# Transformer block with state-space branch, differential attention and mixture of experts

A Trainium2 kernel in Tile, and a series of changes to it. Each change is traced through the code, then its result is given.

The kernel projects the input with split high and low F32R products, runs a state-space branch from the `proj_u` results, and fills the gaps of that branch with the query and value projections. Attention then works over eight query tiles and four heads: PE forms the scores in PSUM, VectorE masks a block and takes the row maximum, and ScalarE exponentiates with a running sum. The two branches are mixed, normalised, routed and passed through 32 experts with gathered rows. Large SBUF buffers are numbered slots that `Slots` hands out and takes back, and `Area` packs named views into such slots. The framework derives the waits between engines and DMAs from the bytes that each instruction reads and writes.

## The inputs

The reference program's inputs, by name, type and shape:

~~~text
x: float32 [1, 1024, 1024]
w_in: float32 [1, 1024, 2048]
lam_q1: float32 [1, 64]
lam_k1: float32 [1, 64]
lam_q2: float32 [1, 64]
lam_k2: float32 [1, 64]
subln_g: float32 [1, 128]
ssm_a_re: float32 [1, 32, 64]
ssm_a_im: float32 [1, 32, 64]
ssm_log_dt: float32 [1, 32]
ssm_b_re: float32 [1, 32, 64, 16]
ssm_b_im: float32 [1, 32, 64, 16]
ssm_c_re: float32 [1, 32, 16, 64]
ssm_c_im: float32 [1, 32, 16, 64]
ssm_d: float32 [1, 32, 16]
w_glu: float32 [1, 512, 512]
b_glu: float32 [1, 512]
w_out: float32 [1, 1024, 1024]
ln1_g: float32 [1, 1024]
ln1_b: float32 [1, 1024]
w_router_group: float32 [1, 1024, 4]
w_router_expert: float32 [1, 1024, 32]
w_exp_gate: float32 [1, 32, 1024, 512]
w_exp_up: float32 [1, 32, 1024, 512]
w_exp_down: float32 [1, 32, 512, 1024]
ln2_g: float32 [1, 1024]
ln2_b: float32 [1, 1024]
~~~

## The kernel

This version passes the check below. Parts that the changes do not touch are left out, as marked.

~~~python
import math
from collections import deque
from contextlib import ExitStack
import concourse.bass as bass
import concourse.tile as tile
from concourse import mybir
from concourse.bass import ds
from concourse.masks import make_identity
from concourse._compat import with_exitstack
F32 = mybir.dt.float32
F32R = mybir.dt.float32r
BF16 = mybir.dt.bfloat16
I32 = mybir.dt.int32
AF = mybir.ActivationFunctionType
ALU = mybir.AluOpType
AX = mybir.AxisListType
P = 128
D = 1024
T = 1024
NT = T // P
KT = D // P
NH = 4
NG = 32
NE = 32
MAXOV = 15
LAM_INIT = 0.8 - 0.6 * math.exp(0.0)
ALPHA = 2.0 ** 0.25
EPS = 1e-5
NSLOT = 25
NONE = 4096
ORDERED = (mybir.EngineType.PE, mybir.EngineType.Activation, mybir.EngineType.DVE, mybir.EngineType.Pool,
           mybir.EngineType.SP)
STATS, MULS, ADDS, NGRP = 'VVVVVAVV', 'QQGGGVGQ', 'VVVVVVVV', 1
GB = 0
ASK, GLU, WO = (6, 12), (15, 16, 1, 20, 21, 1), (22, 24, 26, 30)
FILLS = [(ASK[0], ("ask", 2)), (ASK[1], ("ask", 3))]
for half in range(2):
    a, b, c = GLU[3 * half:3 * half + 3]
    FILLS += [(a, ("pre", half))] + [(int(b + c * k), ("glu", k, half)) for k in range(4)]
FILLS += [(u, ("wo", j)) for j, u in enumerate(WO)]
WPOS = 3
NPL = 3
NEARSPL = 0
NEARLY, NMX, NXT = 4, 3, 4
ORDER = (4, 5, 6, 7, 0, 1, 2, 3)
BATCH = {3: 4, 5: 2, 7: 2}
class Slots:
    def __init__(self):
        self.free, self.of, self.n = deque(), {}, 0
    def more(self, pool, n):
        self.free.extend((pool, self.n + j) for j in range(n))
        self.n += n
    def get(self, shape, dt, name):
        key = self.free.popleft()
        t = self.at(key, shape, dt, name)
        self.of[id(t)] = (key, t)
        return t
    def at(self, key, shape, dt, name):
        return key[0].tile(shape, dt, tag=f"slot{key[1]}", name=name)
    def take(self, n):
        return [self.free.popleft() for _ in range(n)]
    def back(self, keys):
        self.free.extend(keys)
    def put(self, *tiles):
        for t in tiles:
            k, _ = self.of.pop(id(t))
            self.free.append(k)
class Area:
    def __init__(self, sl, n, name, key=None):
        self.sl, self.key = sl, key
        self.tiles = [sl.get([P, 2048], F32, f"{name}{j}") if key is None else sl.at(key, [P, 2048], F32, name)
                      for j in range(n)]
        self.used, self.at, self.turn = [0] * n, {}, {}
    def get(self, name, shape, dt=F32, bufs=1, parts=P):
        if bufs > 1:
            self.turn[name] = (self.turn.get(name, -1) + 1) % bufs
            name = f"{name}:{self.turn[name]}"
        n = math.prod(shape) * mybir.dt.size(dt) // 4
        if name not in self.at:
            j = next(j for j, u in enumerate(self.used) if u + n <= 2048)
            self.at[name] = j, self.used[j], n
            self.used[j] += -(-n // 8) * 8
        j, first, most = self.at[name]
        assert n <= most, name
        v = self.tiles[j][:parts, first:first + n]
        if dt != F32:
            v = v.bitcast(dt)
        axes = "abcd"[:len(shape)]
        return v.rearrange(f"p ({' '.join(axes)}) -> p {' '.join(axes)}", **dict(zip(axes, shape)))
    def close(self):
        if self.key is None:
            self.sl.put(*self.tiles)
@with_exitstack
def tile_kernel(ctx: ExitStack, tc: tile.TileContext, I: dict, out: bass.AP, dbg=None):
    nc = tc.nc
    V, S, G, PE, SP = nc.vector, nc.scalar, nc.gpsimd, nc.tensor, nc.sync
    dbg = dbg or {}
    cp = ctx.enter_context(tc.tile_pool(name="const", bufs=1))
    dram = ctx.enter_context(tc.tile_pool(name="scratch", bufs=1, space=bass.MemoryType.DRAM))
    psum = ctx.enter_context(tc.tile_pool(name="psum", bufs=1, space=bass.MemoryType.PSUM, reuse_waits="tile"))
    turn = [0]
    big = ctx.enter_context(tc.tile_pool(name="big", bufs=1))
# ... lines 103 to 105 left out
    wts_, n_wt = (wa[:, 0], wa[:, 1], wb[:, 0], wb[:, 1]), [0]
    misc = Area(sl, 1, "misc")
    def bank(name, which=0):
        if which == 1:
            turn[0] ^= 1
            which = 2 + turn[0]
        return psum.tile([P, 512], F32, tag=f"bank{which}", name=name, bufs=1 if which else 2)
    def bank2(name):
        return psum.tile([P, 1024], F32, tag="bank_pair", name=name, bufs=2)
    def dump(name, t):
        if name in dbg:
            SP.dma_start(dbg[name], t)
    h_dram = dram.tile([T, D], F32, name="h_dram")
    moe_dram = dram.tile([2 * T, D], F32, name="moe_dram")
    u_dram = dram.tile([4, P, 8, P], F32, name="u_dram")
    ident = cp.tile([P, P], F32, name="ident")
    make_identity(nc, ident)
    S.copy(cp.tile([P, 1], F32, name="warm"), ident[:, 0:1])
    def sub(out_, a, b, eng=V):
        eng.tensor_tensor(out=out_, in0=a, in1=b, op=ALU.subtract)
    def mul(out_, a, b, eng=V):
        eng.tensor_tensor(out=out_, in0=a, in1=b, op=ALU.mult)
    def add(out_, a, b, eng=V):
        return eng.tensor_tensor(out=out_, in0=a, in1=b, op=ALU.add)
    def stt(out_, a, s, b, op0, op1):
        return V.scalar_tensor_tensor(out=out_, in0=a, scalar=s, in1=b, op0=op0, op1=op1)
    def ts(out_, a, s1, op0, s2=None, op1=None, eng=V):
        if op1 is None:
            return eng.tensor_scalar(out=out_, in0=a, scalar1=s1, scalar2=None, op0=op0)
        else:
            return eng.tensor_scalar(out=out_, in0=a, scalar1=s1, scalar2=s2, op0=op0, op1=op1)
    def split(hi, lo, raw, eng=V):
        S.copy(hi, raw)
        sub(lo, raw, hi.bitcast(F32), eng)
    HALVES = (slice(0, 512), slice(512, D))
    x2 = I["x"][0]
    PQ = {'S': S, 'G': G, 'P': SP}['S']
    w_in = I["w_in"][0]
    xh = [sl.get([P, 2, T], F32R, f"xh{k2}") for k2 in range(4)]
    xl = [sl.get([P, 2, T], F32R, f"xl{k2}") for k2 in range(4)]
    xraw = [sl.get([P, 2, D], F32, f"xr{t2}") for t2 in range(4)]
    wraw = {}
    def load_w(ct):
        r = misc.get("wr", [KT, P])
        SP.dma_start(r, w_in[:, ct * P:(ct + 1) * P].rearrange("(k p) n -> p k n", p=P))
        wraw[ct] = r
    tmpp = Area(sl, 4, "ssmt")
    a_in = tmpp.get("a_in", [4, 64], parts=NG)
    ea = tmpp.get("ea", [NG + 2])
    lamv = tmpp.get("lamv", [4, 64])
    G.dma_start(ea[:, 0:NG], I["ssm_log_dt"][0].partition_broadcast(P))
    for j in range(2):
        S.dma_start(a_in[:, j, :], I["ssm_a_re"][0])
        S.dma_start(a_in[:, 2 + j, :], I["ssm_a_im"][0])
    for j, nm in enumerate(("lam_q1", "lam_k1", "lam_q2", "lam_k2")):
        G.dma_start(lamv[:, j, :], I[nm][0].partition_broadcast(P))
    for t_ in range(NT):
        SP.dma_start(xraw[t_ // 2][:, t_ % 2, :], x2[t_ * P:(t_ + 1) * P, :])
        if t_ == WPOS:
            load_w(12)
    def turn_x(half):
        hs = slice(half * 512, half * 512 + 512)
        for kt in range(KT):
            b_ = bank(f"xT{kt}_{half}", kt % 2)
            for q in range(4):
                t_ = 4 * half + q
                PE.transpose(b_[:, q * P:(q + 1) * P], xraw[t_ // 2][:, t_ % 2, kt * P:(kt + 1) * P], ident)
            split(xh[kt // 2][:, kt % 2, hs], xl[kt // 2][:, kt % 2, hs], b_)
    def split_w(ct):
        if ct not in wraw:
            load_w(ct)
        raw = wraw.pop(ct)
        wts = []
        for k4 in range(2):
            wt = wts_[n_wt[0] % 4]
            n_wt[0] += 1
            split(wt[:, 0], wt[:, 1], raw[:, 4 * k4:4 * k4 + 4, :])
            wts.append(wt)
        return wts
    def proj(ct):
# ... lines 186 to 190 left out
        def products(kt, halves):
            h_, l_ = xh[kt // 2][:, kt % 2, :], xl[kt // 2][:, kt % 2, :]
            for n, (w_, x_) in enumerate(((0, h_), (0, l_), (1, h_))):
                for hs in halves:
                    PE.matmul(o[:, hs], wt[kt // 4][:, w_, kt % 4, :], x_[:, hs],
                              start=(kt == 0 and n == 0), stop=(kt == KT - 1 and n == 2))
# ... lines 197 to 203 left out
    def proj_u(c4):
        o = proj(12 + c4)
        ut = sl.get([P, 8, P], F32, f"ut{c4}")
        for half in range(2):
            S.copy(ut[:, :, half * 64:half * 64 + 64],
                   o[:, half * 512:half * 512 + 512].rearrange("p (b s) -> p s b", s=8))
        SP.dma_start(u_dram[c4], ut)
        sl.put(ut)
        if c4 % 2 == 0:
            UTs[c4 // 2] = sl.get([P, 2, 8, P], F32, f"UT{c4}")
        UT = UTs[c4 // 2][:, c4 % 2, :, :]
        for s_ in range(8):
            tau = 7 - s_
            SP.dma_start(UT[16 * tau:16 * tau + 16],
                         u_dram[c4].rearrange("(g c) s b -> s c g b", c=16)[s_])
    UTs, zT, qr, vv = {}, {}, {}, {}
    proj_u(0)
    load_w(13)
    spp = Area(sl, 2, "ssmp")
    B1 = sl.get([P, 4, 512], F32, "B1")
    b1, b2, b3, b4 = (B1[:, j, :].rearrange("p (g c) -> p g c", c=16) for j in range(4))
    SP.dma_start(b1[0:64], I["ssm_b_re"][0].rearrange("g p c -> p g c"))
    SP.dma_start(b1[64:P], I["ssm_b_im"][0].rearrange("g p c -> p g c"))
    SP.dma_start(b2[0:64], I["ssm_b_im"][0].rearrange("g p c -> p g c"))
    SP.dma_start(b2[64:P], I["ssm_b_re"][0].rearrange("g p c -> p g c"))
    cin = sl.get([P, 2, 4, 2, 64], F32, "cin")
    for v, pair in enumerate((("ssm_c_re", "ssm_c_im"), ("ssm_c_im", "ssm_c_re"))):
        for j, nm in enumerate(pair):
            SP.dma_start(cin[:, v, :, j, :], I[nm][0].rearrange("(t g) c p -> (g c) t p", t=4))
    n_tmp = [0]
    KEPT = ("mag", "LR", "LI")
    def small(n, name=None, keep=False, shape=None, dt=F32):
        n_tmp[0] += 1
        if keep:
            if name in KEPT:
                return cp.tile([P, n] if shape is None else shape, dt, name=name)
            return tmpp.get(name, [n] if shape is None else shape[1:], dt)
        return tmpp.get(f"tmp{n}_{n_tmp[0] % 40}", [n], dt)
    MAGIC = 12582912.0
    def vexp(x, n, name):
        a = small(n)
        ts(a, x, 89.0, ALU.min, -104.0, ALU.max)
        t0 = small(n)
        ts(t0, a, 1.4426950408889634, ALU.mult, MAGIC, ALU.add)
# ... lines 248 to 267 left out
        sub(k2, k, k1)
        e = small(n, name, keep=True)
        for kk, src, dst in ((k1, p1, p1), (k2, p1, e)):
            f = small(n)
            ts(f, kk, 127.0, ALU.add, 8388608.0, ALU.mult)
            fi = small(n, dt=I32)
            V.tensor_copy(fi, f)
            mul(dst, src, fi.bitcast(F32))
        return e
    def vsincos(x, n, name):
# ... lines 278 to 292 left out
        stt(s1, s0, 8.3321608736e-3, z, ALU.add, ALU.mult)
        s2 = small(n)
        stt(s2, s1, -1.6666654611e-1, z, ALU.add, ALU.mult)
        sn = small(n)
        stt(sn, s2, 1.0, rb, ALU.add, ALU.mult)
        c0 = small(n)
        ts(c0, z, 2.443315711809948e-5, ALU.mult)
        c1 = small(n)
        stt(c1, c0, -1.388731625493765e-3, z, ALU.add, ALU.mult)
        c2 = small(n)
        stt(c2, c1, 4.166664568298827e-2, z, ALU.add, ALU.mult)
# ... lines 304 to 315 left out
        A_ = small(n)
        ts(A_, am, -1.0, ALU.mult, 1.0, ALU.add)
        b0 = small(n)
        ts(b0, am, -1.0, ALU.mult, 2.0, ALU.add)
        B_ = small(n)
        mul(B_, b0, m)
        u0, u1 = small(n), small(n)
        so, co = small(n, name + "s", keep=True), small(n, name + "c", keep=True)
        mul(u0, sn, A_)
        mul(u1, cn, B_)
        add(so, u0, u1)
        u2, u3 = small(n), small(n)
        mul(u2, cn, A_)
        mul(u3, sn, B_)
        sub(co, u2, u3)
        return so, co
    lamp = tmpp.get("lamp", [2, 64])
    mul(lamp, lamv[:, 0::2, :], lamv[:, 1::2, :])
    V.tensor_reduce(out=ea[:, NG:NG + 2], in_=lamp, axis=AX.X, op=ALU.add)
    pa = bank("pa")
    for j in range(2):
        PE.transpose(pa[:, j * NG:(j + 1) * NG], a_in[:, 2 * j:2 * j + 2, :].rearrange("g a p -> g (a p)"),
                     ident[:NG, :NG])
    aa = small(2 * NG, "aa", keep=True)
    V.tensor_copy(aa, pa[:, 0:2 * NG])
    are, aim = aa[:, 0:NG], aa[:, NG:2 * NG]
    eo = vexp(ea, NG + 2, "eo")
    dt_ = eo[:, 0:NG]
    nlam = cp.tile([P, 1], F32, name="nlam")
    sub(nlam, eo[:, NG + 1:NG + 2], eo[:, NG:NG + 1])
    ts(nlam, nlam, LAM_INIT, ALU.subtract)
    em = small(2 * NG, "em", keep=True)
    mul(em[:, 0:NG], are, dt_)
    ts(em[:, NG:2 * NG], em[:, 0:NG], 8.0, ALU.mult)
    mag = vexp(em, 2 * NG, "mag")
    th = small(2 * NG, "th", keep=True)
    mul(th[:, 0:NG], aim, dt_)
    ts(th[:, NG:2 * NG], th[:, 0:NG], 8.0, ALU.mult)
    sn, cs = vsincos(th, 2 * NG, "sc")
    r8 = mag[:, NG:2 * NG]
    LR = small(0, "LR", keep=True, shape=[P, 9, NG])
    LI = small(0, "LI", keep=True, shape=[P, 9, NG])
# ... lines 358 to 361 left out
    for n in (1, 2, 4):
        br = LR[:, n:n + 1, :].broadcast_to([P, n, NG])
        bi = LI[:, n:n + 1, :].broadcast_to([P, n, NG])
        ta = small(0, "pwa", keep=True, shape=[P, 4, NG])
        tb = small(0, "pwb", keep=True, shape=[P, 4, NG])
        mul(ta[:, :n, :], LR[:, 1:n + 1, :], br)
        mul(tb[:, :n, :], LI[:, 1:n + 1, :], bi)
        sub(LR[:, n + 1:2 * n + 1, :], ta[:, :n, :], tb[:, :n, :])
        ta = small(0, "pwa", keep=True, shape=[P, 4, NG])
        tb = small(0, "pwb", keep=True, shape=[P, 4, NG])
        mul(ta[:, :n, :], LR[:, 1:n + 1, :], bi)
        mul(tb[:, :n, :], LI[:, 1:n + 1, :], br)
        add(LI[:, n + 1:2 * n + 1, :], ta[:, :n, :], tb[:, :n, :])
    den, d2, rden = small(NG), small(NG), small(NG, "rden", keep=True)
    mul(den, are, are)
    mul(d2, aim, aim)
# ... lines 378 to 381 left out
    CR, CI = small(NG, "CR", keep=True), small(NG, "CI", keep=True)
# ... lines 383 to 391 left out
    UC = small(0, "UC", keep=True, shape=[P, 7, NG])
    US = small(0, "US", keep=True, shape=[P, 7, NG])
    V.tensor_copy(UC[:, 0, :], cs[:, NG:2 * NG])
    V.tensor_copy(US[0:64, 0, :], sn[0:64, NG:2 * NG])
    ts(US[64:P, 0, :], sn[64:P, NG:2 * NG], -1.0, ALU.mult)
    for j in range(6):
        f0, f1 = small(NG), small(NG)
        mul(f0, UC[:, j, :], UC[:, j, :])
        mul(f1, US[:, j, :], US[:, j, :])
        sub(UC[:, j + 1, :], f0, f1)
        stt(US[:, j + 1, :], UC[:, j, :], 2.0, US[:, j, :], ALU.mult, ALU.mult)
    def bigp(name, shape):
        return spp.get(name, shape[1:])
    BB1 = bigp("BB1", [P, NG, 16])
    BB2 = bigp("BB2", [P, NG, 16])
    proj_u(1)
    ts(b2[0:64], b2[0:64], -1.0, ALU.mult)
    CRb = CR.unsqueeze(2).broadcast_to([P, NG, 16])
    CIb = CI.unsqueeze(2).broadcast_to([P, NG, 16])
    mul(b3, b1, CRb)
    mul(b4, b2, CIb)
    add(BB1, b3, b4)
    mul(b3, b2, CRb)
    mul(b4, b1, CIb)
    sub(BB2, b3, b4)
    sl.put(B1)
    CA = bigp("CA", [P, NG, 16])
    CB = bigp("CB", [P, NG, 16])
    proj_u(2)
    for v, dst in ((0, CA), (1, CB)):
        pc = bank(f"pc{v}")
        for t_ in range(4):
            PE.transpose(pc[:, t_ * P:(t_ + 1) * P], cin[:, v, t_, :, :].rearrange("p a n -> p (a n)"), ident)
        d_ = dst.rearrange("p g c -> p (g c)")
        if v == 0:
            S.copy(d_[0:64], pc[0:64])
            S.mul(d_[64:P], pc[64:P], -1.0)
        else:
            S.mul(d_, pc, -1.0)
    sl.put(cin)
    def phases(n, first, name):
        c_, s_ = bigp(name + "c", [P, NG, n]), bigp(name + "s", [P, NG, n])
        V.memset(c_[:, :, 0:1], 1.0)
        V.memset(s_[:, :, 0:1], 0.0)
        m, j = 1, first
        while m < n:
            cb = UC[:, j, :].unsqueeze(2).broadcast_to([P, NG, m])
            sb = US[:, j, :].unsqueeze(2).broadcast_to([P, NG, m])
            fa = tmpp.get("pha", [NG, 8])
            fb = tmpp.get("phb", [NG, 8])
            mul(fa[:, :, :m], c_[:, :, :m], cb)
            mul(fb[:, :, :m], s_[:, :, :m], sb)
            sub(c_[:, :, m:2 * m], fa[:, :, :m], fb[:, :, :m])
            fa = tmpp.get("pha", [NG, 8])
            fb = tmpp.get("phb", [NG, 8])
            mul(fa[:, :, :m], s_[:, :, :m], cb)
            mul(fb[:, :, :m], c_[:, :, :m], sb)
            add(s_[:, :, m:2 * m], fa[:, :, :m], fb[:, :, :m])
            m, j = 2 * m, j + 1
        return c_, s_
    cL, sL = phases(16, 0, "pl")
    cH, sH = phases(8, 4, "ph")
    dump("LR", LR)
    dump("LI", LI)
    dump("BB1", BB1)
    dump("CB", CB)
    dump("nlam", nlam)
    proj_u(3)
    tmpp.close()
    areas = [Area(sl, 1, f"ssm{j}") for j in range(5)] + [misc]
    where = {"X": 0, "tb": 0, "tv": 0, "Ks": 0, "Dd": 0, "Wm0": 1, "M0": 1, "C0": 1, "Sn0": 1, "Tm": 2, "H": 2, "Gs": 2,
             "Wm1": 3, "M1": 3, "C1": 3, "Sn1": 3, "r1": 4, "r2": 4, "vT": 4, "z2": 5}
    def wk(name, shape, bufs=1):
        return areas[where[name]].get(name, shape[1:], bufs=bufs, parts=shape[0])
    Tms = [wk("Tm", [P, 8, 4, 16], 2) for j in range(2)]
    for j in range(2):
        G.memset(Tms[j], 0.0)
    H = wk("H", [P, 4, P])
    G.memset(H[:, :, 0:1], 0.0)
    def ssm_prepare(u):
        gs = slice(4 * u, 4 * u + 4)
        def power(pw, first):
            return pw[:, first:first + 8, gs].rearrange("p k g -> p g k").unsqueeze(3).broadcast_to([P, 4, 8, 16])
        def per_c(b_):
            return b_[:, gs, :].unsqueeze(2).broadcast_to([P, 4, 8, 16])
        def combine(o, a1, b1_, a2, b2_, op, eng, name):
            t_ = wk(name, [P, 4, 8, 16])
            mul(o, a1, b1_, eng)
            mul(t_, a2, b2_, eng)
            op(o, o, t_, eng)
        X = wk("X", [P, 4, 8, 16])
# ... lines 483 to 493 left out
        Dd = wk("Dd", [16, 4, 16])
        SP.dma_start(Dd, I["ssm_d"][0, gs].partition_broadcast(16))
        mul(Dd, Dd, ident[0:16, 0:16].unsqueeze(1).broadcast_to([16, 4, 16]))
        add(Ks[0:16, :], Ks[0:16, :], Dd.rearrange("p g c -> p (g c)"))
# ... lines 498 to 500 left out
        M = wk(f"M{u % 2}", [P, 4, 8, 16])
        combine(M, per_c(CA), power(LR, 1), per_c(CB), power(LI, 1), add, G, "tb")
        def low(a_):
            return a_[:, gs, :].unsqueeze(2).broadcast_to([P, 4, 8, 16])
        def high(a_):
            return a_[:, gs, :].unsqueeze(3).broadcast_to([P, 4, 8, 16])
        C = wk(f"C{u % 2}", [P, 4, 8, 16])
# ... lines 508 to 511 left out
    def ssm_unit(u, UT, z2, made):
# ... lines 513 to 535 left out
        for g in range(4):
            o = py.rearrange("p (t g c) -> p t g c", g=4, c=16)[:, :, g, :]
            PE.matmul(o, UT[:, uo + g, :], Tm[:, :, g, :], start=True, stop=False)
            PE.matmul(o, H[:, g, :], M[:, g, :, :].rearrange("p t c -> p (t c)"), start=False, stop=True)
        y2 = wk("r1", [P, 512])
        k0 = math.sqrt(2.0 / math.pi)
# ... lines 542 to 547 left out
    def ssm_pair(c4, fill):
        z2 = wk("z2", [P, 8, P])
        if c4 % 2 == 0:
            zT[c4 // 2] = sl.get([P, 2, T], F32, f"zT{c4 // 2}")
        UT = UTs[c4 // 2][:, c4 % 2, :, :]
        for u in (2 * c4, 2 * c4 + 1):
            if u + 1 < NG // 4:
                made[u + 1] = ssm_prepare(u + 1)
# ... lines 556 to 561 left out
            fill(u)
        if c4 % 2 == 1:
            sl.put(UTs.pop(c4 // 2))
        for tq in range(2):
            pz = bank(f"zt{c4}{tq}", tq)
            for t_ in range(4):
                PE.transpose(pz[:, t_ * P:(t_ + 1) * P], z2[:, 4 * tq + t_, :], ident)
            S.mul(zT[c4 // 2][:, c4 % 2, :].rearrange("p (b t) -> p t b", t=8)[:, 4 * tq:4 * tq + 4, :],
                  pz.rearrange("p (t b) -> p t b", t=4), 0.5)
    def proj_q(h):
        o = proj(h)
        if h % 2 == 0:
            qr[h // 2] = sl.get([P, 2, T], F32, f"qr{h // 2}")
        S.mul(qr[h // 2][:, h % 2, :], o, 0.125)
    def proj_v(h):
# ... lines 577 to 582 left out
        for half in range(2):
            b_ = bank(f"v{h}_{half}")
            for q in range(4):
                tk = slice(512 * half + q * P, 512 * half + q * P + P)
                PE.transpose(b_[:, q * P:(q + 1) * P], vT[:, tk], ident)
            S.copy(vv[half][:, :, h * P:(h + 1) * P], b_.rearrange("p (t e) -> p t e", t=4))
    kk = {}
    def proj_k(h):
        o = proj(4 + h)
        t_ = sl.get([P, 2, T], F32R, f"kk{h}")
        S.copy(t_[0:64, 0, :], o[0:64, :])
        S.copy(t_[0:64, 1, :], o[64:P, :])
        sub(t_[64:P, 0, :], o[0:64, :], t_[0:64, 0, :].bitcast(F32))
        sub(t_[64:P, 1, :], o[64:P, :], t_[0:64, 1, :].bitcast(F32))
        kk[h] = t_
    fills = [(proj_q, 0), (proj_q, 1), (proj_q, 2), (proj_q, 3), (proj_v, 0), (proj_v, 1), (proj_v, 2), (proj_v, 3)]
    made[0] = ssm_prepare(0)
    for c4 in range(4):
        ssm_pair(c4, lambda u: fills[u][0](fills[u][1]))
    dump("zT0", zT[0])
    dump("zT1", zT[1])
    for a_ in areas[2:5]:
        a_.close()
    bg = cp.tile([P, 4], F32, name="bg")
    PQ.dma_start(bg, I["b_glu"][0].rearrange("(c p) -> p c", p=P), allow_slow_non_contiguous=True)
    ts(bg, bg, 0.5, ALU.mult)
    gl_ = {}
# ... lines 610 to 622 left out
    def glu(ct, half):
        (wgh, wgl), (zh, zl) = gl_["w"], gl_["z"]
        hs = slice(half * 512, half * 512 + 512)
        o = bank(f"glu{ct}_{half}")
        for kt in range(4):
            for n, (w_, x_) in enumerate(((wgh, zh), (wgh, zl), (wgl, zh))):
                PE.matmul(o, w_[:, kt, ct * P:(ct + 1) * P], x_[:, kt, :],
                          start=(kt == 0 and n == 0), stop=(kt == 3 and n == 2))
        sg = gl_["raw"][:, ct, :]
        S.activation(sg, o, AF.Tanh, bias=bg[:, ct:ct + 1], scale=0.5)
        ts(sg, sg, 0.5, ALU.mult, 0.5, ALU.add, eng=G)
        z_ = zT[ct // 2][:, ct % 2, hs]
        mul(z_, z_, sg)
        if ct == 3:
            sl.put(zh, zl)
            if half == 1:
                sl.put(wgh, wgl, gl_["raw"])
    mhalf = cp.tile([P, 4], F32, name="mhalf")
    G.memset(mhalf, -0.5)
    gcol = cp.tile([P, 1], F32, name="gcol")
    PQ.dma_start(gcol, I["subln_g"][0].rearrange("(p o) -> p o", o=1), allow_slow_non_contiguous=True)
    ts(gcol, gcol, 1.0 - LAM_INIT, ALU.mult)
    aoT = {}
    def sm(name, n, bufs=4):
        return cp.tile([P, n], F32, tag=name, name=name, bufs=bufs)
    def queries(h):
        hi, lo = sl.get([P, 2, T], F32R, f"qh{h}"), sl.get([P, 2, T], F32R, f"ql{h}")
        src = qr[h // 2][:, h % 2, :]
        for c in range(2):
            a, b = slice(64 * c, 64 * c + 64), slice(64 - 64 * c, P - 64 * c)
            S.copy(hi[a, c, :], src[a])
            sub(lo[a, c, :], src[a], hi[a, c, :].bitcast(F32), G)
            G.dma_start(hi[b, c, :], hi[a, c, :])
            G.dma_start(lo[b, c, :], lo[a, c, :])
        if h % 2 == 1:
            sl.put(qr.pop(h // 2))
        return hi, lo
    def scores(h, i, qd, L, j):
        n = P * (i + 1)
        tk = slice(i * P, (i + 1) * P)
        p_ = sl.get([P, 2, T], F32, f"p{h}_{i}")
        nm = sm("nm", 2)
        def products(s_, c):
            for c0 in range(0, n, 512):
                w = min(512, n - c0)
                PE.matmul(s_[:, c0:c0 + w], qd[0][:, c, tk], kk[h][:, c, c0:c0 + w], start=True, stop=False)
                PE.matmul(s_[:, c0:c0 + w], qd[1][:, c, tk], kk[h][:, c, c0:c0 + w], start=False, stop=True)
        def weights(s_, c):
            S.activation(p_[:, c, 0:n], s_[:, 0:n], AF.Exp, bias=nm[:, c:c + 1], accum_out=L[:, j, c:c + 1])
        if n <= 512:
            s2 = bank2(f"s{h}_{i}").rearrange("p (c n) -> p c n", c=2)
            for c in range(2):
                products(s2[:, c, :], c)
            V.memset(s2[0:64, :, n - 64:n], -1e30)
            V.tensor_reduce(out=nm, in_=s2[:, :, 0:n], axis=AX.X, op=ALU.max, negate=True)
            for c in range(2):
                weights(s2[:, c, :], c)
        else:
            for c in range(2):
                s_ = bank2(f"s{h}_{i}_{c}")
                products(s_, c)
                V.memset(s_[0:64, n - 64:n], -1e30)
                V.tensor_reduce(out=nm[:, c:c + 1], in_=s_[:, 0:n], axis=AX.X, op=ALU.max, negate=True)
                weights(s_, c)
        return p_
    def weigh(h, i, p_, L, RL, j, po):
        n = P * (i + 1)
        V.reciprocal(RL[:, j, :], L[:, j, :])
        rho = sm("rho", 1)
        stt(rho, L[:, j, 0:1], nlam, RL[:, j, 1:2], ALU.mult, ALU.mult)
        stt(p_[:, 0, 0:n], p_[:, 1, 0:n], rho, p_[:, 0, 0:n], ALU.mult, ALU.add)
        aT = half.get("aT", [8, P], bufs=2)
        for k0 in range(0, i + 1, 4):
            k1 = min(k0 + 4, i + 1)
            b_ = bank(f"at{h}_{i}_{k0}")
            for k in range(k0, k1):
                PE.transpose(b_[:, (k - k0) * P:(k - k0 + 1) * P], p_[:, 0, k * P:(k + 1) * P], ident)
# ... lines 700 to 718 left out
        def finish():
            b_ = bank(f"ot{h}_{g}")
            for j in range(4):
                PE.transpose(b_[:, j * P:(j + 1) * P], sq[:, 1, j * P:(j + 1) * P], ident)
            S.mul(aoT[g][:, h, :], b_, gcol)
        return finish
    proj_k(0)
    qd = {0: queries(0)}
    proj_k(1)
    qd[1] = queries(1)
    proj_k(2)
    proj_k(3)
    sl.put(*xh, *xl, wa, wb)
    misc.close()
    half = Area(sl, 2, "half")
    units = [x for i in range(NT) for x in ((0, NT - 1 - i), (1, i))]
    units += [(h, i) for i in range(NT - 1, -1, -1) for h in (2, 3)]
    grp, live = {}, {}
    starts, ends = {}, {}
    def start(u):
        h, i = units[u]
        if i // 4 not in aoT:
            aoT[i // 4] = sl.get([P, NH, 512], F32, f"aoT{i // 4}")
        if (h, i // 4) not in grp:
            grp[h, i // 4] = (sm("L", 8, 4).rearrange("p (j c) -> p j c", c=2),
                              sm("RL", 8, 4).rearrange("p (j c) -> p j c", c=2), bank(f"po{h}_{i}", 1))
        live[u] = scores(h, i, qd[h], grp[h, i // 4][0], i % 4)
        starts[h] = starts.get(h, 0) + 1
        if starts[h] == NT:
            sl.put(*qd.pop(h), kk.pop(h))
    woh, wol = [], []
    def ask(h):
        qd[h] = queries(h)
    def wo_part(j):
        raw = sl.get([P, 2, D], F32, f"wo_raw{j}")
        SP.dma_start(raw, I["w_out"][0][j * 256:(j + 1) * 256, :].rearrange("(k p) n -> p k n", p=P))
        a, b = sl.get([P, 2, D], F32R, f"woh{j}"), sl.get([P, 2, D], F32R, f"wol{j}")
        for m in range(2):
            split(a[:, m, :], b[:, m, :], raw[:, m, :], G)
        sl.put(raw)
        woh.append(a)
        wol.append(b)
# ... lines 761 to 763 left out
    LEAD, LATE = 2, 3
    late = {}
    for u in range(LEAD):
        start(u)
    for u, (h, i) in enumerate(units):
        if u + LEAD < len(units):
            start(u + LEAD)
# ... lines 771 to 784 left out
    lnb = sl.get([P, 2, D], F32, "lnb")
    SP.dma_start(lnb[:, 0, :], I["ln1_g"][0].partition_broadcast(P))
    SP.dma_start(lnb[:, 1, :], I["ln1_b"][0].partition_broadcast(P))
    LG = cp.tile([P, NT, 36], F32, name="LG")
    def layernorm(t_, w_, o_, gb, quick=False):
        st = sm("st", 12, 2)
        for j, hs in enumerate(HALVES):
            V.bn_stats(out=st[:, 6 * j:6 * j + 6], in_=t_[:, hs])
        mv = sm("mv", 2, 2)
# ... lines 794 to 806 left out
        return add(o_, w_, gb[:, 1, :]), power
    rp = Area(sl, 2, "route")
    def rtile(name, shape, dt=F32, bufs=1):
        return rp.get(name, shape, dt, bufs)
    def bc(a, axis, shape):
        return a.unsqueeze(axis).broadcast_to([P, *shape])
# ... lines 813 to 815 left out
    iof = cp.tile([P, P], F32, name="iof")
# ... lines 817 to 819 left out
    vals = cp.tile([P, 2, NT, 3], F32, name="vals")
# ... lines 821 to 828 left out
    one = cp.tile([P, P], BF16, name="one")
    G.memset(one, 1.0)
    flat = [a_.rearrange("p k g -> p (k g)").bitcast(BF16) for a_ in (LR, LI)]
    O = flat[0][:, 0:2 * NT * NE].rearrange("p (k t e) -> p k t e", k=2, t=NT)
    A = rtile("A", [NT, NE], BF16)
    Sx = flat[1][:, 0:(NT + 1) * NE].rearrange("p (t e) -> p t e", e=NE)
    V.memset(Sx[:, 0, :], 0.0)
    rk = cp.tile([P, 2, NT], F32, name="rk")
    table = rtile("table", [3 * NE])
    V.memset(table, 0.0)
    idx = cp.tile([P, 2, NE], I32, name="idx")
    WT = cp.tile([P, NE], F32, name="WT")
    first = cp.tile([P, NE], F32, name="first")
    def route(i0, n, eng):
# ... lines 843 to 869 left out
        elx = rtile("elx", [n, 8], bufs=2)
        stt(elx, oh1, -1e30, el, ALU.mult, ALU.add)
        m2, oh2 = first_max(elx, 8, "b")
        e2 = rtile("e2", [n], bufs=2)
        sub(e2, m2, m1, eng)
        S.activation(e2, e2, AF.Exp)
        for k, oo in enumerate((oh1, oh2)):
            mul(O[:, k, ti, :].rearrange("p t (g j) -> p t g j", g=4), bc(goh, 3, [n, 4, 8]), bc(oo, 2, [n, 4, 8]))
        add(A[:, ti, :], O[:, 0, ti, :], O[:, 1, ti, :])
        pr = bank(f"rank{i0}", 3)[:, 0:n * NE]
        PE.matmul(pr, tri, A[:, ti, :].rearrange("p t e -> p (t e)"), start=True, stop=False)
        for i in range(i0, i0 + n):
            add(Sx[:, i + 1, :], Sx[:, i, :], A[:, i, :], eng)
        PE.matmul(pr, one, Sx[:, ti, :].rearrange("p t e -> p (t e)"), start=False, stop=True)
        gsum = rtile("gsum", [n], bufs=2)
        V.tensor_reduce(out=gsum, in_=ge, axis=AX.X, op=ALU.add)
# ... lines 886 to 909 left out
    mxs = sl.take(NMX)
    xa, ha = Area(sl, NXT // 2, "xa"), Area(sl, 1, "ha")
    early = sl.take(len(sl.free))
    for pos, i in enumerate(ORDER):
        tk = slice(i * P, (i + 1) * P)
        xt = xa.get("xt", [D], bufs=NXT)
        SP.dma_start(xt, x2[tk, :])
        mx = sl.at(mxs[pos % NMX], [P, 2, KT, P], F32R, f"mx{i}")
        ao, q = aoT[i // 4], slice(P * (i % 4), P * (i % 4) + P)
        for j, src in enumerate((ao[:, 0:2, q], ao[:, 2:4, q], zT[0][:, :, tk], zT[1][:, :, tk])):
            split(mx[:, 0, 2 * j:2 * j + 2, :], mx[:, 1, 2 * j:2 * j + 2, :], src)
        quick = pos == NT - 1
        o = [bank2(f"mix{i}")] if not quick else [bank2(f"mix{i}{hs.start}") for hs in HALVES]
        def mix(hs, kt, n, m_, w_):
            PE.matmul(o[-(hs.start > 0)][:, hs], mx[:, m_, kt, :], (woh, wol)[w_][kt // 2][:, kt % 2, hs],
                      start=(kt == 0 and n == 0), stop=(kt == KT - 1 and n == 2))
        passes = [(kt, n, m_, w_) for kt in range(KT) for n, (m_, w_) in enumerate(((0, 0), (0, 1), (1, 0)))]
        for hs, p_ in ((hs, p_) for hs in HALVES for p_ in passes) if quick else ((hs, p_) for p_ in passes for hs in HALVES):
            mix(hs, *p_)
# ... lines 929 to 933 left out
        normed, power = layernorm(xt, xt, xt, lnb, quick)
        SP.dma_start(h_dram[tk, :], xt)
        hT = ha.get("hT", [KT, P], bufs=2)
        for hf in range(2):
# ... lines 938 to 958 left out
    NRAW, NSPL, NXG = 12, 3, 5
    NLENT = 3
# ... lines 961 to 967 left out
    def gx(e):
        return gxs[e % NXG // 2][:, e % NXG % 2, :]
    def deep(n):
        if NSPL <= n < NSPL + NLENT:
            return lent[n - NSPL], NRAW + NLENT
        return raw_ring[(n if n < NSPL else n - NLENT) % NRAW], NRAW + (NLENT if n < NRAW + NSPL + NLENT else 0)
# ... lines 974 to 976 left out
    def gather(dst, ix):
        return G.indirect_dma_start(out=dst, out_offset=None, in_=h_dram[:, :],
                             in_offset=bass.IndirectOffsetOnAxis(ap=ix, axis=0),
                             bounds_check=T - 1, oob_is_err=False)
    def scatter(src, ix):
        G.indirect_dma_start(out=moe_dram[:, :], out_offset=bass.IndirectOffsetOnAxis(ap=ix, axis=0),
                             in_=src, in_offset=None, bounds_check=2 * T - 1, oob_is_err=False)
    order = []
    for e in range(NE):
# ... lines 986 to 991 left out
    def rows(a, kt):
        return a[:, 512 * (kt // 4) + kt % 4:512 * (kt // 4) + 512:4]
    def places(a, kt):
        return a[:, 256 * (kt // 2) + kt % 2:256 * (kt // 2) + 256:2]
# ... lines 996 to 1011 left out
    def split_next():
# ... lines 1013 to 1026 left out
        st_["split"] += 1
    def tokens(e, parts=1):
        g_ = gx(e)
        b_ = bank2(f"xT{e}")
        xT[e] = t_ = xes[e % 2]
        n = KT // parts
        for k0 in range(0, KT, n):
            for kt in range(k0, k0 + n):
                PE.transpose(b_[:, kt * P:(kt + 1) * P], rows(g_, kt), ident)
            split(t_[:, 0, k0:k0 + n], t_[:, 1, k0:k0 + n], b_[:, k0 * P:(k0 + n) * P].rearrange("p (k q) -> p k q", q=P))
    def gate(e):
        S.activation(hd[:, 0, :], acc.pop((e, "g")), AF.Silu)
    def gated(e):
        mul(hd[:, 1, :], acc.pop((e, "u")), hd[:, 0, :])
    def turn_hidden(e):
        b_ = bank(f"hT{e}", 1)
        for kt in range(4):
            PE.transpose(b_[:, kt * P:(kt + 1) * P], places(hd[:, 1, :], kt), ident)
        t_ = hes[e % 2]
        split(t_[:, 0], t_[:, 1], b_.rearrange("p (k q) -> p k q", k=4))
        hid[e] = t_
    def product(e, m):
        a, b = hls.pop((e, m))
        j = int(m[1])
        if m[0] == "d":
# ... lines 1052 to 1054 left out
            for k in range(2):
                kt = 2 * j + k
                passes = list(enumerate(((0, a), (0, b), (1, a))))
                for hs, (n, (x_, w_)) in ([(hs, p_) for hs in HALVES for p_ in passes] if e == NE - 1 else
                                          [(hs, p_) for p_ in passes for hs in HALVES]):
                    PE.matmul(y[:, hs], hid[e][:, x_, kt, :], w_[:, k, hs],
                              start=(kt == 0 and n == 0), stop=(kt == 3 and n == 2))
        else:
# ... lines 1063 to 1065 left out
            for k in range(4):
                kt = 4 * j + k
                for n, (x_, w_) in enumerate(((0, a), (0, b), (1, a))):
                    PE.matmul(o, xT[e][:, x_, kt, :], w_[:, k, :],
                              start=(kt == 0 and n == 0), stop=(kt == KT - 1 and n == 2))
    def result(e):
        y = acc.pop((e, "y"))
        yo = yos[:, e % 2, :]
        for hs in HALVES if e == NE - 1 else (slice(0, D),):
            S.mul(yo[:, hs], y[:, hs], WT[:, e:e + 1])
            stt(yo[:, hs], gx(e)[:, hs], first[:, e:e + 1], yo[:, hs], ALU.mult, ALU.add)
        scatter(yo, idx[:, 1, e:e + 1])
        if e + NXG < NE:
            gather(gx(e + NXG), idx[:, 0, e + NXG:e + NXG + 1])
    over = {}
    def overflow_blocks(key):
        op = over["area"] = Area(sl, 1, "over", key)
        def rtile(name, shape):
            return op.get(f"{name}{shape}", shape)
# ... lines 1085 to 1105 left out
        meta = cp.tile([P, 1 + MAXOV], I32, name="meta")
        V.tensor_copy(meta, metaf)
        return meta, m128, ovs
    def overflow_places(m128, ovs):
        def rtile(name, shape):
            return over["area"].get(f"{name}{shape}", shape)
# ... lines 1112 to 1121 left out
        place = cp.tile([P, 2, NT], F32, name="place")
        stt(place, qd_, -float(P), rk, ALU.mult, ALU.add)
        blk = cp.tile([P, 2, NT], F32, name="blk")
# ... lines 1125 to 1128 left out
    def keep_order():
        traced, prev = nc.cur_bb.bb.instructions, {}
        at = next(k for k, i in enumerate(traced) if i is pins[0])
        for i in traced[at:]:
            if i.engine not in ORDERED:
                continue
            if i.engine in prev:
                tc.add_manual_dep(i, prev[i.engine].name,
                                  mybir.DependencyInfo(mybir.DependencyClass.NoSync, mybir.DependencyReason.DATA),
                                  reason="keep_order")
            prev[i.engine] = i
    def refill():
        while st_["load"] < min(len(order), st_["split"] + deep(st_["load"])[1]):
            load_next()
    def borrow():
        nonlocal hes, yos
        he_all = sl.at(lent[0], [P, 2, 2, 4, P], F32R, "he")
        hes = [he_all[:, j] for j in range(2)]
        gxs[1] = sl.at(lent[1], [P, 2, D], F32, "gx1")
        yos = sl.at(lent[2], [P, 2, D], F32, "yo")
        for j in (2, 3):
            G.memset(gx(j), 0.0)
            gather(gx(j), idx[:, 0, j:j + 1])
# ... lines 1152 to 1302 left out
_INS = ["x", "w_in", "lam_q1", "lam_k1", "lam_q2", "lam_k2", "subln_g", "ssm_a_re", "ssm_a_im", "ssm_log_dt",
        "ssm_b_re", "ssm_b_im", "ssm_c_re", "ssm_c_im", "ssm_d", "w_glu", "b_glu", "w_out", "ln1_g", "ln1_b",
        "w_router_group", "w_router_expert", "w_exp_gate", "w_exp_up", "w_exp_down", "ln2_g", "ln2_b"]
_OUT = ((1, T, D), "float32")
def kernel(**inputs):
# ... lines 1308 to 1312 left out
    for name in _INS:
        a = _np.ascontiguousarray(inputs[name])
        arrays[f"in_{name}_dram"] = a
        aps[name] = nc.dram_tensor(f"in_{name}_dram", a.shape, mybir.dt.from_np(a.dtype), kind="ExternalInput").ap()
    out = nc.dram_tensor("out_0_dram", _OUT[0], F32, kind="ExternalOutput").ap()
# ... lines 1318 to 1322 left out
~~~

## The check

Each version is built for the chip and then run in the instruction-level simulator with its race detector on. The run must end, and the outputs must be finite and agree with the reference within bounds. A version can fail by a data race (a PSUM bank conflict among them), a semaphore race, a deadlock, NaN or inf, wrong values, a read of memory that it has not written, or a refusal by the build. The simulator fills memory that was never written with NaN and refuses most reads of bytes that still belong to an earlier tile. Tile gives a tile its slot at its first write; tiles of one tag take their slots in the order in which the code first writes them, while other ready work may be reordered; a deadlock over slots is found when the kernel is built.

## Change 1, to the kernel above

~~~diff
--- before.py
+++ after.py
@@ -149,16 +149,6 @@
         r = misc.get("wr", [KT, P])
         SP.dma_start(r, w_in[:, ct * P:(ct + 1) * P].rearrange("(k p) n -> p k n", p=P))
         wraw[ct] = r
-    tmpp = Area(sl, 4, "ssmt")
-    a_in = tmpp.get("a_in", [4, 64], parts=NG)
-    ea = tmpp.get("ea", [NG + 2])
-    lamv = tmpp.get("lamv", [4, 64])
-    G.dma_start(ea[:, 0:NG], I["ssm_log_dt"][0].partition_broadcast(P))
-    for j in range(2):
-        S.dma_start(a_in[:, j, :], I["ssm_a_re"][0])
-        S.dma_start(a_in[:, 2 + j, :], I["ssm_a_im"][0])
-    for j, nm in enumerate(("lam_q1", "lam_k1", "lam_q2", "lam_k2")):
-        G.dma_start(lamv[:, j, :], I[nm][0].partition_broadcast(P))
     for t_ in range(NT):
         SP.dma_start(xraw[t_ // 2][:, t_ % 2, :], x2[t_ * P:(t_ + 1) * P, :])
         if t_ == WPOS:
@@ -217,19 +207,10 @@
             SP.dma_start(UT[16 * tau:16 * tau + 16],
                          u_dram[c4].rearrange("(g c) s b -> s c g b", c=16)[s_])
     UTs, zT, qr, vv = {}, {}, {}, {}
-    proj_u(0)
-    load_w(13)
+    for c4 in range(4):
+        proj_u(c4)
     spp = Area(sl, 2, "ssmp")
-    B1 = sl.get([P, 4, 512], F32, "B1")
-    b1, b2, b3, b4 = (B1[:, j, :].rearrange("p (g c) -> p g c", c=16) for j in range(4))
-    SP.dma_start(b1[0:64], I["ssm_b_re"][0].rearrange("g p c -> p g c"))
-    SP.dma_start(b1[64:P], I["ssm_b_im"][0].rearrange("g p c -> p g c"))
-    SP.dma_start(b2[0:64], I["ssm_b_im"][0].rearrange("g p c -> p g c"))
-    SP.dma_start(b2[64:P], I["ssm_b_re"][0].rearrange("g p c -> p g c"))
-    cin = sl.get([P, 2, 4, 2, 64], F32, "cin")
-    for v, pair in enumerate((("ssm_c_re", "ssm_c_im"), ("ssm_c_im", "ssm_c_re"))):
-        for j, nm in enumerate(pair):
-            SP.dma_start(cin[:, v, :, j, :], I[nm][0].rearrange("(t g) c p -> (g c) t p", t=4))
+    tmpp = Area(sl, 4, "ssmt")
     n_tmp = [0]
     KEPT = ("mag", "LR", "LI")
     def small(n, name=None, keep=False, shape=None, dt=F32):
@@ -329,6 +310,15 @@
         mul(u3, sn, B_)
         sub(co, u2, u3)
         return so, co
+    a_in = tmpp.get("a_in", [4, 64], parts=NG)
+    for j in range(2):
+        PQ.dma_start(a_in[:, j, :], I["ssm_a_re"][0])
+        PQ.dma_start(a_in[:, 2 + j, :], I["ssm_a_im"][0])
+    ea = small(NG + 2, "ea", keep=True)
+    PQ.dma_start(ea[:, 0:NG], I["ssm_log_dt"][0].partition_broadcast(P))
+    lamv = tmpp.get("lamv", [4, 64])
+    for j, nm in enumerate(("lam_q1", "lam_k1", "lam_q2", "lam_k2")):
+        PQ.dma_start(lamv[:, j, :], I[nm][0].partition_broadcast(P))
     lamp = tmpp.get("lamp", [2, 64])
     mul(lamp, lamv[:, 0::2, :], lamv[:, 1::2, :])
     V.tensor_reduce(out=ea[:, NG:NG + 2], in_=lamp, axis=AX.X, op=ALU.add)
@@ -404,7 +394,12 @@
         return spp.get(name, shape[1:])
     BB1 = bigp("BB1", [P, NG, 16])
     BB2 = bigp("BB2", [P, NG, 16])
-    proj_u(1)
+    B1 = sl.get([P, 4, 512], F32, "B1")
+    b1, b2, b3, b4 = (B1[:, j, :].rearrange("p (g c) -> p g c", c=16) for j in range(4))
+    PQ.dma_start(b1[0:64], I["ssm_b_re"][0].rearrange("g p c -> p g c"))
+    PQ.dma_start(b1[64:P], I["ssm_b_im"][0].rearrange("g p c -> p g c"))
+    PQ.dma_start(b2[0:64], I["ssm_b_im"][0].rearrange("g p c -> p g c"))
+    PQ.dma_start(b2[64:P], I["ssm_b_re"][0].rearrange("g p c -> p g c"))
     ts(b2[0:64], b2[0:64], -1.0, ALU.mult)
     CRb = CR.unsqueeze(2).broadcast_to([P, NG, 16])
     CIb = CI.unsqueeze(2).broadcast_to([P, NG, 16])
@@ -417,7 +412,10 @@
     sl.put(B1)
     CA = bigp("CA", [P, NG, 16])
     CB = bigp("CB", [P, NG, 16])
-    proj_u(2)
+    cin = sl.get([P, 2, 4, 2, 64], F32, "cin")
+    for v, pair in enumerate((("ssm_c_re", "ssm_c_im"), ("ssm_c_im", "ssm_c_re"))):
+        for j, nm in enumerate(pair):
+            PQ.dma_start(cin[:, v, :, j, :], I[nm][0].rearrange("(t g) c p -> (g c) t p", t=4))
     for v, dst in ((0, CA), (1, CB)):
         pc = bank(f"pc{v}")
         for t_ in range(4):
@@ -456,7 +454,6 @@
     dump("BB1", BB1)
     dump("CB", CB)
     dump("nlam", nlam)
-    proj_u(3)
     tmpp.close()
     areas = [Area(sl, 1, f"ssm{j}") for j in range(5)] + [misc]
     where = {"X": 0, "tb": 0, "tv": 0, "Ks": 0, "Dd": 0, "Wm0": 1, "M0": 1, "C0": 1, "Sn0": 1, "Tm": 2, "H": 2, "Gs": 2,
@@ -637,6 +634,11 @@
             sl.put(zh, zl)
             if half == 1:
                 sl.put(wgh, wgl, gl_["raw"])
+    negr = cp.tile([1, P], F32R, name="negr")
+    G.memset(negr.bitcast(F32)[:, 0:64], -1e30)
+    G.memset(negr.bitcast(F32)[:, 64:P], 0.0)
+    oner = cp.tile([1, 64], F32R, name="oner")
+    G.memset(oner.bitcast(F32), 1.0)
     mhalf = cp.tile([P, 4], F32, name="mhalf")
     G.memset(mhalf, -0.5)
     gcol = cp.tile([P, 1], F32, name="gcol")
@@ -666,14 +668,14 @@
             for c0 in range(0, n, 512):
                 w = min(512, n - c0)
                 PE.matmul(s_[:, c0:c0 + w], qd[0][:, c, tk], kk[h][:, c, c0:c0 + w], start=True, stop=False)
-                PE.matmul(s_[:, c0:c0 + w], qd[1][:, c, tk], kk[h][:, c, c0:c0 + w], start=False, stop=True)
+                PE.matmul(s_[:, c0:c0 + w], qd[1][:, c, tk], kk[h][:, c, c0:c0 + w], start=False, stop=c0 + w < n)
+            PE.matmul(s_[:, n - 64:n], negr, oner, start=False, stop=True)
         def weights(s_, c):
             S.activation(p_[:, c, 0:n], s_[:, 0:n], AF.Exp, bias=nm[:, c:c + 1], accum_out=L[:, j, c:c + 1])
         if n <= 512:
             s2 = bank2(f"s{h}_{i}").rearrange("p (c n) -> p c n", c=2)
             for c in range(2):
                 products(s2[:, c, :], c)
-            V.memset(s2[0:64, :, n - 64:n], -1e30)
             V.tensor_reduce(out=nm, in_=s2[:, :, 0:n], axis=AX.X, op=ALU.max, negate=True)
             for c in range(2):
                 weights(s2[:, c, :], c)
@@ -681,7 +683,6 @@
             for c in range(2):
                 s_ = bank2(f"s{h}_{i}_{c}")
                 products(s_, c)
-                V.memset(s_[0:64, n - 64:n], -1e30)
                 V.tensor_reduce(out=nm[:, c:c + 1], in_=s_[:, 0:n], axis=AX.X, op=ALU.max, negate=True)
                 weights(s_, c)
         return p_
~~~

All four `proj_u` calls now run first, the small parameter loads and their tiles come later on `PQ`, and the score mask becomes a matmul of `negr` and `oner`. Two things are to be checked: whether that matmul lowers exactly `s_[0:64, n - 64:n]` within an open accumulation group, and whether the slots that `tmpp`, `B1` and `cin` now take are free of earlier use when first written.

`negr` holds 64 elements of -1e30 and 64 of 0.0, and `oner` holds 64 ones. Their product over K = 1 is -1e30 in rows 0 to 63 and 0 in rows 64 to 127, on `s_[:, n - 64:n]`. For n up to 512 these columns lie in the only piece, and for 640 to 1024 in the piece `512:n`. There `stop=c0 + w < n` is false, so the group is open, and the new matmul has `start=False, stop=True`. The Trainium skill's page "PSUM — Partial Sum Buffer" states that such a matmul adds where an earlier one set the bits. A score vanishes beside -1e30, and adding 0 changes nothing, so exactly the block is masked.

`Slots.get` pops only keys in `free`. With `B1` or `cin` alive, two `UTs`, two `spp` and four `tmpp` slots make nine; the kernel above held ten inside `proj_u(1)`. A reused key has the same tag, so its first write waits for the former tile's release. Four DMAs fill `b1` and `b2`, and the `cin` loop fills every `v`, `j`. Both places hold.

Verdict: it passes the check.

Result: the version passed the check.

## Change 2, to the kernel above

~~~diff
--- before.py
+++ after.py
@@ -329,6 +329,15 @@
         mul(u3, sn, B_)
         sub(co, u2, u3)
         return so, co
+    a_in = tmpp.get("a_in", [4, 64], parts=NG)
+    for j in range(2):
+        PQ.dma_start(a_in[:, j, :], I["ssm_a_re"][0])
+        PQ.dma_start(a_in[:, 2 + j, :], I["ssm_a_im"][0])
+    ea = small(NG + 2, "ea", keep=True)
+    PQ.dma_start(ea[:, 0:NG], I["ssm_log_dt"][0].partition_broadcast(P))
+    lamv = tmpp.get("lamv", [4, 64])
+    for j, nm in enumerate(("lam_q1", "lam_k1", "lam_q2", "lam_k2")):
+        PQ.dma_start(lamv[:, j, :], I[nm][0].partition_broadcast(P))
     lamp = tmpp.get("lamp", [2, 64])
     mul(lamp, lamv[:, 0::2, :], lamv[:, 1::2, :])
     V.tensor_reduce(out=ea[:, NG:NG + 2], in_=lamp, axis=AX.X, op=ALU.add)
~~~

A second set of loads into `a_in`, `ea` and `lamv` is added before `lamp`, with `ea` obtained through `small`, and the first set stays. Two things are to be checked: whether the repeated `tmpp.get` names yield the same bytes with both writes ordered before the readers, and whether the extra step of `n_tmp` leaves every live temporary under a name of its own that fits `tmpp`.

`Area.get` allots bytes only if `name not in self.at`; otherwise it returns the recorded place. `a_in` and `lamv` are requested again as `[4, 64]`, and `small(NG + 2, "ea", keep=True)` ends in `tmpp.get`, since "ea" is not in `KEPT`, with the same 34 floats. Each pair of DMAs therefore puts one source into one set of bytes, for `ea` and `lamv` from G and then from S. The Trainium skill's page "DMA: Bandwidth & Descriptors" states that queues do not order two DMAs. The waits generated for overlapping writes do, and `mul(lamp, ...)`, the transposes into `pa` and `vexp(ea, NG + 2, "eo")` follow in the code and wait for them.

`n_tmp[0]` is 0 at this point, and the next call is for `aa`, so every later count rises by one. Names `tmp{n}_{n_tmp[0] % 40}` coincide only for equal n and counts a multiple of 40 apart, and a uniform shift keeps every difference. The same requests are new, in the same order and sizes, so first fit over four tiles of 2048 floats gives the offsets that the passing kernel uses.

Verdict: it passes the check.

Result: the version passed the check.

## Change 3, on top of change 1

~~~diff
--- before.py
+++ after.py
@@ -668,8 +668,7 @@
             for c0 in range(0, n, 512):
                 w = min(512, n - c0)
                 PE.matmul(s_[:, c0:c0 + w], qd[0][:, c, tk], kk[h][:, c, c0:c0 + w], start=True, stop=False)
-                PE.matmul(s_[:, c0:c0 + w], qd[1][:, c, tk], kk[h][:, c, c0:c0 + w], start=False, stop=c0 + w < n)
-            PE.matmul(s_[:, n - 64:n], negr, oner, start=False, stop=True)
+                PE.matmul(s_[:, c0:c0 + w], qd[1][:, c, tk], kk[h][:, c, c0:c0 + w], start=False, stop=True)
         def weights(s_, c):
             S.activation(p_[:, c, 0:n], s_[:, 0:n], AF.Exp, bias=nm[:, c:c + 1], accum_out=L[:, j, c:c + 1])
         if n <= 512:
~~~

The matmul of `negr` and `oner` is removed from `products`, and the second score matmul again always carries `stop=True`. Two things are to be checked: whether each accumulation group over `s_[:, c0:c0 + w]` is opened and closed correctly, and whether some instruction still masks `s_[0:64, n - 64:n]` before `V.tensor_reduce` and the `AF.Exp` activation read it.

For each piece `s_[:, c0:c0 + w]`, the `qd[0]` matmul carries `start=True, stop=False` and the `qd[1]` matmul `start=False, stop=True`. For n = 1024 that is two pieces in two banks, for n up to 512 one piece in one bank. Every group is opened once and closed once, so the raw scores are right.

In the version it starts from, both `V.memset` masks are already gone, and the product of `negr` and `oner` alone put -1e30 on `s_[0:64, n - 64:n]`. With it removed, `products` is followed directly by `V.tensor_reduce` over `0:n`, and `weights` applies `AF.Exp` to `s_[:, 0:n]`. At i = 0, n is 128: rows 0 to 63 should weigh 64 keys and now weigh 128. Their forbidden scores enter the maximum `nm`, the sum in `L` through `accum_out`, and `p_[:, 0, 0:n]`, which `weigh` transposes for the values. This happens in all 8 query tiles and 4 heads, so 512 of 1024 tokens attend to keys that must have weight 0. The attention output of those rows, and everything computed from it, is wrong.

Verdict: it gives wrong values.

Result: the version gave wrong values.

~~~text
output 0 (1, 1024, 1024): relative error 2.410e-01 (under 2e-2 is asked for); farthest at (0, 46, 457): 15.85080623626709 for -7.2524189949035645
~~~

## Change 4, on top of change 2

~~~diff
--- before.py
+++ after.py
@@ -465,7 +465,6 @@
     dump("BB1", BB1)
     dump("CB", CB)
     dump("nlam", nlam)
-    proj_u(3)
     tmpp.close()
     areas = [Area(sl, 1, f"ssm{j}") for j in range(5)] + [misc]
     where = {"X": 0, "tb": 0, "tv": 0, "Ks": 0, "Dd": 0, "Wm0": 1, "M0": 1, "C0": 1, "Sn0": 1, "Tm": 2, "H": 2, "Gs": 2,
~~~

The call `proj_u(3)` before `tmpp.close()` is removed, and the repeated loads of `a_in`, `ea` and `lamv` stay. Two things are to be checked: whether `UTs[1][:, 1]` is written before `ssm_pair(3, ...)` passes it to its matmuls, and whether the weights that the next `proj` call takes through `split_w` and `wraw` are those of its own `ct`.

`UTs[1]` is created in `proj_u(2)`, where `c4 % 2 == 0`, with shape `[P, 2, 8, P]`. `proj_u` writes it by eight DMAs, one per `s_`, each filling 16 partitions of `UTs[c4 // 2][:, c4 % 2, :, :]`. With c4 = 2 these cover all 128 partitions of index 0, or 4096 of the 8192 bytes per partition. The deleted call was the one with c4 = 3, which addressed index 1. `for c4 in range(4)` still reaches `ssm_pair` at c4 = 3; it takes `UT = UTs[c4 // 2][:, c4 % 2, :, :]`, index 1, and `ssm_unit` passes `UT[:, uo + g, :]` to `PE.matmul`. The tile's slot is a recycled key from `sl.free`, and these 4096 bytes were not written under it. The simulator refuses the read; a chip would use stale bytes as input.

`split_w` pops `wraw` by `ct` and calls `load_w(ct)` if the key is missing. The next projection is `proj_q(0)` with ct = 0, so its lookup is by its own key. The repeated loads of `a_in`, `ea` and `lamv` stay inside `tmpp` and touch neither place. The run ends at the unwritten half.

Verdict: it reads memory that it has not written, or goes out of bounds.

Result: the version read memory that it had not written, or went out of bounds.

~~~text
RuntimeError: Attempt to read data for sbuf tensor UT2_593 (id: 39) accessed memory that's potentially conflicting with
  - xr2_89 (line 59, id: 21)
~~~
